# A change to a kernel

A Trainium2 kernel in raw Bass. Each change is traced through the code before it is run; then its result is given, and at the end why.

## The inputs

From the reference program:

~~~python
D_MODEL = 1024
BATCH = 1
SEQ = 512
DEPTH = 1
GRID_W = 64
CTX_LEN = 256
EPS = 1e-6
D_MIX = D_MODEL
D_GROUP = D_MIX // 4
CONV_A = 31
CHUNK_B = 128
HEADS_B = 4
HEAD_DIM_C = 64
HEADS_C = D_GROUP // HEAD_DIM_C
GROUPS_C = 2
STATE_C = 128
CONV_C = 5
CHUNK_C = 128
HEAD_DIM_D = 64
HEADS_D = D_GROUP // HEAD_DIM_D
LORA_W = 64
LORA_A = 64
LORA_G = 128
GN_EPS_D = 64e-5
N_KEYS = 128
N_EXPERTS = N_KEYS * N_KEYS
PEER_HEADS = 8
PEER_DK = 256
PEER_TOPK = 16
PEER_BLOCK = 128
C_XBC = D_GROUP + 2 * GROUPS_C * STATE_C
A_COLS = 2 * D_GROUP
B_COLS = 2 * D_GROUP
C_COLS = D_GROUP + C_XBC + 2 * HEADS_C
D_COLS = 3 * D_GROUP + 2 * LORA_W + 2 * LORA_A + LORA_G
OFF_B = A_COLS
OFF_C = OFF_B + B_COLS
OFF_D = OFF_C + C_COLS
IN_COLS = OFF_D + D_COLS
kernel_name = "hybrid_headgroup_diffusion_block"
~~~

The reference program's inputs, by name, type and shape:

~~~text
x: float32 [1, 512, 1024]
c: float32 [1, 1024]
ctx: float32 [1, 256, 1024]
c_ctx: float32 [1024]
ada_w: float32 [1, 1024, 6144]
ada_b: float32 [1, 6144]
norm_mix_g: float32 [1, 1024]
norm_ffn_g: float32 [1, 1024]
w_in: float32 [1, 1024, 3208]
w_out: float32 [1, 1024, 1024]
a_conv_w: float32 [1, 31, 256]
a_conv_b: float32 [1, 256]
a_ln_g: float32 [1, 256]
a_ln_b: float32 [1, 256]
b_ln_g: float32 [1, 256]
b_ln_b: float32 [1, 256]
b_ws: float32 [1, 4, 128, 128]
b_bs: float32 [1, 4, 128]
c_conv_w: float32 [1, 5, 768]
c_conv_b: float32 [1, 768]
c_dt_bias: float32 [1, 2, 4]
c_a_log: float32 [1, 2, 4]
c_d: float32 [1, 4]
c_norm_g: float32 [1, 256]
d_mu_prev: float32 [1, 1152]
d_mu_next: float32 [1, 1152]
d_w0: float32 [1, 2, 256]
d_w2: float32 [1, 2, 64, 256]
d_a0: float32 [1, 2, 256]
d_a2: float32 [1, 2, 64, 256]
d_g2: float32 [1, 128, 256]
d_k_k: float32 [1, 256]
d_k_a: float32 [1, 256]
d_r_k: float32 [1, 4, 64]
d_gn_g: float32 [1, 256]
d_gn_b: float32 [1, 256]
peer_wq: float32 [1, 1024, 2048]
peer_k1: float32 [1, 128, 128]
peer_k2: float32 [1, 128, 128]
peer_u: float32 [1, 16384, 1024]
peer_v: float32 [1, 16384, 1024]
final_g: float32 [1024]
~~~

## The kernel

This version passes the check below. Parts that the changes do not touch are left out, as marked.

~~~python
from contextlib import ExitStack
import numpy as np
import concourse.bass as bass
from concourse import mybir
F32 = mybir.dt.float32
U32 = mybir.dt.uint32
U8 = mybir.dt.uint8
ALU = mybir.AluOpType
ACT = mybir.ActivationFunctionType
AX = mybir.AxisListType
P = 128
D = 1024
KT = D // P
SEQ, CTX = 512, 256
NLAT, NCTX = SEQ // P, CTX // P
NTILE = NLAT + NCTX
TOK = SEQ + CTX
EPS = 1e-6
OFF_B, OFF_C, OFF_D = 512, 1024, 2056
TAPS_A, TAPS_C = 31, 5
HEADS = 4
LOGW = float(np.exp(-0.5))
PH, TOPK, NKEY, NEXP = 8, 16, 128, 16384
HEAD_PARTS = ((0, 2), (2, 3), (3, 4), (4, 5), (5, PH))
LEVELS = 7
COL_TILES = ([(128 * j, "a") for j in range(4)] + [(OFF_B + 128 * j, "u") for j in range(2)]
             + [(OFF_B + 256 + 128 * j, "v") for j in range(2)]
             + [(OFF_C + 256 + 128 * j, "c") for j in range(6)]
             + [(OFF_C + 128 * j, "z") for j in range(2)]
             + [(OFF_D + 128 * j, "d") for j in range(9)])
DT_AFTER = 13
BETWEEN = {(14, 0): ["a_tok"], (15, 0): ["dt_exp"], (16, 1): ["c_silu"], (17, 0): ["c_tok", "a_std"],
           (18, 0): ["a_back", "b_std"], (18, 1): ["c_decay"], (19, 0): ["b_mix"], (19, 1): ["G0", "state0"],
           (20, 0): ["state1"], (20, 1): ["Y0", "G1"], (21, 0): ["state2"], (21, 1): ["Y1", "G2"],
           (22, 0): ["state3"], (22, 1): ["Y2", "G3"], (23, 0): ["state4"], (23, 1): ["Y3"], (24, 0): ["state5"]}
ADA_HALVES = []
_count = {"ada_slot0": 32, "ada_slot1": 32, "w_slot3": 96, "x4": 32, "x5": 32}
for _m in range(16):
    _kb = (119, 111, 103, 95, 87)[_m % 5] if _m < 10 else (159, 167)[_m % 2]
    _name = list(_count)[_m % 5 if _m < 10 else _m % 2]
    _count[_name] += 16
    ADA_HALVES.append((_kb, _name, _count[_name]))
COLS = {}
_n = 0
for _name, _c in (("mixg", 8), ("acw", 62), ("acb", 2), ("alg", 2), ("alb", 2), ("ccw", 30), ("ccb", 6),
                  ("mup", 9), ("mun", 9), ("w0", 4), ("a0", 4), ("kk", 2), ("ka", 2), ("rk", 2),
                  ("gng", 2), ("gnb", 2), ("cng", 2)):
    COLS[_name] = (_n, _c)
    _n += _c
NCOL = _n
ROWS = {"blg": (0, 256), "blb": (256, 256), "dtb": (512, 8), "alog": (520, 8), "cd": (528, 4)}
NROW = 532
IDENT, LT, LE, GT, GE, NLT, NLE, NGT, NGE, ONES, BLK, KEY1, KEY2 = range(13)
NMAT = 11
def build_program(nc, A, out):
    ctx = ExitStack()
    with ctx:
        sem_cache = {}
        def sem(name):
            if name not in sem_cache:
                sem_cache[name] = ctx.enter_context(nc.semaphore(name))
            return sem_cache[name]
        arena = ctx.enter_context(nc.sbuf_tensor("arena", [P, 200 * 256], F32))
        levels = ctx.enter_context(nc.sbuf_tensor("levels", [P, 2 * LEVELS, P], U8))
        psum = ctx.enter_context(nc.psum_tensor("psum", [P, 8 * 512], F32))
        h_dram = nc.dram_tensor("h_scratch", (SEQ, D), F32, kind="Internal").ap()
        mod_dram = nc.dram_tensor("mod_scratch", (1, 8 * 512), F32, kind="Internal").ap()
        h2_dram = nc.dram_tensor("h2_scratch", (SEQ, D), F32, kind="Internal").ap()
        def at(kb, *shape):
            n = int(np.prod(shape))
            v = arena[:, int(kb * 256):int(kb * 256) + n]
            names = "abcd"[:len(shape)]
            if len(shape) == 1:
                return v
            return v.rearrange(f"p ({' '.join(names)}) -> p {' '.join(names)}",
                               **{k: s for k, s in zip(names, shape)})
        def bank(b, *shape):
            n = int(np.prod(shape)) if shape else 512
            v = psum[:, b * 512:b * 512 + n]
            if len(shape) < 2:
                return v
            names = "abcd"[:len(shape)]
            return v.rearrange(f"p ({' '.join(names)}) -> p {' '.join(names)}",
                               **{k: s for k, s in zip(names, shape)})
        mats = at(0, 14, P)
        mat = lambda i: mats[:, i, :]
        scanm = at(9, TOK)
        cols = at(12, NCOL)
        col = lambda name, j=0: cols[:, COLS[name][0] + j:COLS[name][0] + j + 1]
# ... lines 90 to 115 left out
        XN = [at(179 + 4 * i, D) for i in range(2)]
# ... lines 117 to 121 left out
        XT = at(87, KT, TOK)
# ... lines 123 to 129 left out
        Cx = at(171, 6, TOK)
        rows = at(189, NROW)
        bsb = at(191.5, 2, P)
        wsT = at(192.5, HEADS, P)
# ... lines 134 to 161 left out
        AR = [at(111 + 12 * d, 2, NTILE, 2, P) for d in range(2)]
# ... lines 163 to 165 left out
        KAR = [at(base[d], 2, 2, 256) for d in range(2)]
        BAR = [at(base[d] + 4, 2, 2, 256) for d in range(2)]
        NA = [at(base[d] + 8, 2, 2, P) for d in range(2)]
# ... lines 169 to 172 left out
        KB = [at(181 + 2 * d, 2, 256) for d in range(2)]
# ... lines 174 to 195 left out
        osq = at(190, D)
        s_all = at(64, NLAT, PH, 2, P)
        Ur = [at(32 + 4 * i, D) for i in range(8)]
        Vr = [at(k, D) for k in (13, 17, 21, 25, 188, 192, 196, 100)]
# ... lines 200 to 204 left out
        def own(name, shape, dt=F32):
            return ctx.enter_context(nc.sbuf_tensor(name, shape, dt))
        NH = NLAT * PH
# ... lines 208 to 215 left out
        diag = at(7, 2, P)
        idx_all = own("idx_all", [P, NH * 16], U32)
        act_all = at(9, NH * 16)
        top_all = at(11, NH * 16)
        idxU = own("idxU", [P, 2, 16], U32)
        idxV = own("idxV", [P, 2, 16], U32)
# ... lines 222 to 235 left out
            def __init__(self, eng, name):
                self.e, self.n, self.done = eng, 0, sem(f"{name}_done")
            def do(self, ins):
                self.n += 1
                ins.then_inc(self.done, 1)
            def sync(self):
                self.e.wait_ge(self.done, self.n)
            def step(self, ins):
                self.do(ins)
                self.sync()
# ... lines 246 to 249 left out
        def take(pe, name, b, readers=1):
            if owed[b]:
                pe.wait_ge(bank_free[b], owed[b])
            uses[b] += 1
            owed[b] += readers
            use_of[name] = (b, uses[b])
            return b
        def full(e, name):
            b, k = use_of[name]
            e.wait_ge(bank_full[b], k)
            return b
        def give(ins, b):
            ins.then_inc(bank_full[b], 1)
        block = ctx.enter_context(nc.Block())
        ORDER = [[0, 1, 2, 3, 4, 5], [1, 0, 5, 4, 3, 2]]
        fL = float(P)
        @block.tensor
        def _(pe):
            def mm(o, l, r, start=True, stop=True, **k):
                return pe.matmul(o, l, r, start=start, stop=stop, **k)
            def tr(o, i):
                return pe.transpose(o, i, mat(IDENT))
# ... lines 272 to 294 left out
            def a_tok():
                pe.wait_ge(sem("a_conv"), 1)
                for t in range(2):
                    b = take(pe, f"at{t}", 5 + t)
                    for i in range(NLAT):
                        last = tr(bank(b)[:, i * P:(i + 1) * P], Ah[:, t, i * P:(i + 1) * P])
                    give(last, b)
            def a_back():
                pe.wait_ge(sem("a_norm"), 1)
                for t in range(2):
                    b = take(pe, f"ab{t}", 6 + t)
                    for i in range(NLAT):
                        last = tr(bank(b)[:, i * P:(i + 1) * P], At[:, i, t * P:(t + 1) * P])
                    give(last, b)
            def b_mix():
                pe.wait_ge(sem("b_norm"), 1)
                for t in range(2):
                    b = take(pe, f"bm{t}", 4 + t)
                    for i in range(NLAT):
                        for hp in range(2):
                            h = 2 * t + hp
                            last = mm(bank(b)[64 * hp:64 * hp + 64, i * P:(i + 1) * P],
                                      vt[:, i, h * 64:(h + 1) * 64], wsT[:, h, :])
                    give(last, b)
            def c_tok():
                pe.wait_ge(sem("c_conv"), 1)
                for t in range(4):
                    for q in range(2):
                        b = take(pe, f"ct{t}{q}", 4 + (2 * t + q) % 4)
                        for gg in range(3):
                            g = 3 * q + gg
                            last = tr(bank(b)[:, gg * P:(gg + 1) * P], Cx[:, t, g * P:(g + 1) * P])
                        give(last, b)
            def c_decay():
                pe.wait_ge(sem("c_da"), 1)
                b = take(pe, "dec", 6)
                for m, which in enumerate((LE, GT, GE, LT, ONES)):
                    last = mm(bank(b)[:, m * 48:(m + 1) * 48], mat(which), das)
                give(last, b)
            def chunk_scores(i):
                b = take(pe, f"G{i}", 4 + i % 2)
                sl = slice(CTX + i * P, CTX + (i + 1) * P)
                for gr in range(2):
                    last = mm(bank(b)[:, gr * P:(gr + 1) * P], Cx[:, 2 + gr, sl], Cx[:, 4 + gr, sl])
                give(last, b)
                for d in range(2):
                    n = 2 * i + d
                    pe.wait_ge(sem("c_segrhs"), n + 1)
                    b = take(pe, f"seg{n}", 6 + d)
                    give(mm(bank(b), mat((GT, LT)[d]), seg[d].rearrange("p a b -> p (a b)")), b)
            def chunk_outputs(i):
                b = take(pe, f"yc{i}", 4 + i % 2)
                pe.wait_ge(sem("c_M"), 2 * i + 2)
                for h in range(HEADS):
                    for d in range(2):
                        last = mm(bank(b)[:, h * 64:(h + 1) * 64], Lm[d][:, h, :],
                                  xdt[d][:, i, h * 64:(h + 1) * 64], d == 0, d == 1)
                give(last, b)
            def chunk_state(step):
                for d in range(2):
# ... lines 355 to 362 left out
                    if step < NTILE - 1:
# ... lines 364 to 369 left out
                        give(last, b)
            def between(j, part):
                for name in BETWEEN.get((j, part), ()):
                    if name == "a_tok":
                        a_tok()
# ... lines 375 to 389 left out
            pe.wait_ge(sem("params"), 16 * 7)
            for j, (_, part) in enumerate(COL_TILES):
                w = wring[j % 4]
                pe.wait_ge(sem(f"w_slot{j % 4}"), 16 * (j // 4 + 1))
                b = take(pe, f"p{j}", j % 2)
                if part in "zv":
                    for i in range(NLAT):
                        for k in range(KT):
                            last = mm(bank(b)[:, i * P:(i + 1) * P], XT[:, k, CTX + i * P:CTX + (i + 1) * P],
                                      w[:, k, :], k == 0, k == KT - 1)
                else:
                    for k in range(KT):
                        last = mm(bank(b), w[:, k, :], XT[:, k, CTX:], k == 0, k == KT - 1)
                give(last, b)
                between(j, 0)
                if part in "cd":
                    b = take(pe, f"pc{j}", 2 + j % 2)
                    for k in range(KT):
# ... lines 408 to 417 left out
            def adaln_row(n):
                b = take(pe, f"adaB{n}", 6 + n % 2)
                for q in range(2):
                    _, loaded, count = ADA_HALVES[2 * n + q]
                    pe.wait_ge(sem(loaded), count)
                    for k in range(4):
                        last = mm(bank(b)[0:1, :], csil[:, 4 * q + k, 0:1], adaB[2 * n + q][:, k, :],
                                  q + k == 0, False)
                    last.then_inc(sem("adaB_used"), 1)
                pe.wait_ge(sem(f"adaB_bias{n % 2}"), 16 * (n // 2 + 1))
                give(mm(bank(b)[0:1, :], mat(ONES)[0:1, 0:1], mod_row[n % 2][0:1, :], False, True), b)
# ... lines 429 to 581 left out
            pe.wait_ge(sem("keys"), 32)
            for hh in range(16):
                w_loads = len(range(hh % 3, len(COL_TILES), 4))
                pe.wait_ge(sem(f"w_slot{hh % 3}"), 16 * (w_loads + hh // 3 + 1))
                for q in range(2):
                    b = take(pe, f"wp{hh}{q}", 2 + (2 * hh + q) % 4)
                    for j in range(4):
                        k = 4 * q + j
                        last = mm(bank(b)[:, j * P:(j + 1) * P], wqr[hh % 3][:, k * P:(k + 1) * P],
                                  mat(KEY1 + hh % 2))
                    give(last, b)
            pe.wait_ge(sem("w_out"), 16 * 3)
# ... lines 594 to 601 left out
            def transposed_rows(i):
                pe.wait_ge(sem("f_ready"), i + 1)
                for q in range(2):
                    b = take(pe, f"ft{i}{q}", 4 + q)
                    for j in range(4):
                        k = 4 * q + j
                        last = tr(bank(b)[:, j * P:(j + 1) * P], f_tok[:, i, k * P:(k + 1) * P])
                    give(last, b)
                pe.wait_ge(sem("fT_ready"), 2 * (i + 1))
            def scores(i, n):
                b = take(pe, f"s{i}{n}", 6 + n % 2)
                for k in range(KT):
                    last = mm(bank(b), fT[:, k, :], Wp[:, k, n * 512:(n + 1) * 512], k == 0, k == KT - 1)
                give(last, b)
# ... lines 616 to 618 left out
            for i in range(NLAT):
                b0 = 2 * (i % 2)
                for q in range(2):
                    take(pe, f"acc{i}{q}", b0 + q)
                    mm(bank(b0 + q), zmat, zrhs, True, False, skip_group_check=True)
                for part, (h0, h1) in enumerate(HEAD_PARTS):
                    with pe.Fori(0, h1 - h0) as hh:
                        n = i * PH + h0
                        for s in range(TOPK):
                            pe.wait_ge(sem("diag_ready"), hh * TOPK + (n * TOPK + s + 1))
                            pe.wait_ge(sem(f"v_slot{s % 8}"), hh * 32 + (n * 32 + 16 * (s // 8 + 1)))
                            mm(bank(b0), diag[:, s % 2, :], Vr[s % 8][:, 0:512], False, False, skip_group_check=True)
                            mm(bank(b0 + 1), diag[:, s % 2, :], Vr[s % 8][:, 512:], False, False,
                               skip_group_check=True).then_inc(sem("v_used"), 1)
                    if part < 4 and i + 1 < NLAT:
                        if part == 0:
                            transposed_rows(i + 1)
                        scores(i + 1, part)
                for q in range(2):
                    give(mm(bank(b0 + q), zmat, zrhs, False, True, skip_group_check=True), b0 + q)
        @block.sync
        def _(sp):
            def ld(dst, src, s):
                sp.dma_start(dst, src).then_inc(sem(s), 16)
# ... lines 643 to 653 left out
            for n in (2, 3):
                b, k = use_of[f"adaA{n - 2}"]
                sp.wait_ge(bank_full[b], k)
                ld(adaA[n % 2], A["ada_w"][n], f"ada_slot{n % 2}")
            ld(rows, A["rows"], "params")
            ld(bsb, A["bsb"], "params")
            ld(wsT, A["wsT"], "params")
# ... lines 661 to 670 left out
            for j in range(len(COL_TILES)):
                if j >= 4:
                    pr = COL_TILES[j - 4][1]
                    b, k = use_of[f"pc{j - 4}" if pr in "cd" else f"p{j - 4}"]
                    sp.wait_ge(bank_full[b], k)
                ld(wring[j % 4], A["w_in"][j], f"w_slot{j % 4}")
            for m in range(16):
# ... lines 678 to 684 left out
                elif m >= 5:
                    sp.wait_ge(sem("adaB_used"), m - 4 if m < 10 else m - 1)
                ld(adaB[m], A["ada_w"][4 + n][:, 4 * q:4 * q + 4, :], ADA_HALVES[m][1])
                if m == 1:
                    for row in range(2):
                        ld(mod_row[row][0:1, :], A["adab_b"][:, row, :], f"adaB_bias{row}")
                if q == 0 and n >= 2:
                    sp.wait_ge(sem("mod_saved"), 16 * (n - 1))
                    ld(mod_row[n % 2][0:1, :], A["adab_b"][:, n, :], f"adaB_bias{n % 2}")
                if q == 1 and n >= 1:
                    sp.wait_ge(sem("mod_row"), n)
                    sp.dma_start(mod_dram[:, (n - 1) * 512:n * 512], mod_row[(n - 1) % 2][0:1, :])\
# ... lines 697 to 702 left out
            sp.wait_ge(sem("d_rounds"), 1)
            for hh in range(16):
                if hh >= 3:
                    b, k = use_of[f"wp{hh - 3}1"]
                    sp.wait_ge(bank_full[b], k)
                ld(wqr[hh % 3], A["wqT"][hh], f"w_slot{hh % 3}")
            sp.wait_ge(sem("y_done"), 4)
            ld(w_o[:, 0:1, :], A["w_out"][:, 0:1, :], "w_out")
# ... lines 711 to 718 left out
            sp.wait_ge(sem("h2_saved"), 16 * NLAT)
            sp.wait_ge(sem("s_ready"), 4 * NLAT)
            ld(hfin, h2_dram.rearrange("(i p) d -> p i d", p=P), "hfin")
            ld(rowF, A["fin_g"], "hfin")
# ... lines 723 to 727 left out
        def _(e):
            a = Engine(e, "act")
            act = e.activation
            def free(b):
                e.sem_inc(bank_free[b], 1)
            def signal(name):
                e.sem_inc(sem(name), 1)
            nstd = [0]
            def std(o, i, scale, eps):
                nstd[0] += 1
                e.wait_ge(sem("var_ready"), nstd[0])
                a.step(act(o, i, ACT.Sqrt, scale=scale, bias=eps))
                signal("std_ready")
# ... lines 741 to 745 left out
            for g in range(NTILE):
                if g < NCTX:
                    e.wait_ge(sem(f"x{g}"), 16)
                else:
                    e.wait_ge(sem("h_sum"), g - 1)
                a.step(act(sqs, Xst[g], ACT.Square, accum_out=stat[:, g:g + 1]))
# ... lines 752 to 754 left out
            for g in range(NTILE):
                c = 1 if g < NCTX else 0
                for q in range(2):
                    b = full(e, f"xt{g}{q}")
# ... lines 759 to 764 left out
                    signal("xt_ready")
            def between(j, part):
                for name in BETWEEN.get((j, part), ()):
                    if name == "a_tok":
                        for t in range(2):
# ... lines 770 to 773 left out
                    elif name == "dt_exp":
                        e.wait_ge(sem("dt_abs"), 1)
                        a.step(act(tmp48b, tmp48b, ACT.Exp, scale=-1.0))
                        a.step(act(aneg, rows[:, 520:528], ACT.Exp))
                        signal("dt_exp")
                    elif name == "c_silu":
# ... lines 780 to 784 left out
                    elif name == "c_tok":
                        for t in range(4):
                            dst = (xs_t if t < 2 else B_t)
                            for q in range(2):
                                b = full(e, f"ct{t}{q}")
# ... lines 790 to 821 left out
            e.wait_ge(sem("params"), 16 * 7)
            for j, (_, part) in enumerate(COL_TILES):
                b = full(e, f"p{j}")
                if part == "a":
                    a.step(act(Araw[:, j, :], bank(b), ACT.Sigmoid if j >= 2 else ACT.Copy))
                elif part == "u":
                    a.step(act(ut[:, j - 4, :], bank(b), ACT.Copy))
                elif part in "zv":
                    t = (j - 6) if part == "v" else (j - 14)
                    dst = (vt if part == "v" else zt)[:, :, t * P:(t + 1) * P]
                    a.step(act(dst, bank(b, NLAT, P), ACT.Copy if part == "v" else ACT.Silu))
                elif part == "c":
                    a.step(act(Cp[:, j - 8, 262:774], bank(b), ACT.Copy))
                else:
                    a.step(act(Dp[:, j - 16, 259:771], bank(b), ACT.Copy))
                free(b)
                if part not in "cd":
                    signal("part_" + part)
                between(j, 0)
                if part in "cd":
                    b = full(e, f"pc{j}")
                    if part == "c":
                        a.step(act(Cp[:, j - 8, 2:258], bank(b)[:, 0:CTX], ACT.Copy))
                    else:
                        a.step(act(Dp[:, j - 16, 1:257], bank(b)[:, 0:CTX], ACT.Copy))
                    free(b)
                    signal("part_" + part)
                    between(j, 1)
            def adaln_row(n):
                b = full(e, f"adaB{n}")
                a.step(act(mod_row[n % 2][0:1, :], bank(b)[0:1, :], ACT.Copy))
                free(b)
                signal("mod_row")
# ... lines 855 to 868 left out
            for d in range(2):
# ... lines 870 to 894 left out
                a.step(act(qb[:, d], cv[:, :, :, P - 1], ACT.Exp, scale=-LOGW))
                for n, (src, sg) in enumerate(((Wx, -LOGW), (cen, -LOGW), (cen, LOGW)) if d == 0 else
                                              ((cen, LOGW), (Wx, LOGW), (Wx, -LOGW))):
                    if 3 * d + n:
# ... lines 899 to 920 left out
                        free(b)
                        signal(f"invR{d}")
                for d in range(2):
                    b = full(e, f"Z{r}{d}")
                    a.step(act(Zs[d], bank(b)[:, 0:256], ACT.Copy))
                    free(b)
                    signal(f"d_Z{d}")
                for d in range(2):
                    b = full(e, f"SA{r}{d}")
                    a.step(act(SAs[d], bank(b)[:, 0:256], ACT.Copy))
                    free(b)
                    signal(f"d_SA{d}")
            for t in range(2):
                b = full(e, f"gate{t}")
                a.step(act(gD[:, t, :], bank(b), ACT.Copy))
                free(b)
            signal("d_gate")
            std(lnst[:, 1, :], lnst[:, 0, :], 1.0 / 64, eps_c[:, 2:3])
            for t in range(2):
                b = full(e, f"db{t}")
                a.step(act(yT[:, 6 + t, :], bank(b), ACT.Identity, scale=col("gng", t), bias=col("gnb", t)))
                free(b)
            signal("d_back")
            for hh in range(16):
                for q in range(2):
                    b = full(e, f"wp{hh}{q}")
                    a.step(act(Wp[:, 4 * q:4 * q + 4, hh * P:(hh + 1) * P], bank(b, 4, P), ACT.Copy))
                    free(b)
            signal("wp_ready")
            for i in range(NLAT):
                e.wait_ge(sem("h2_ready"), i + 1)
                a.step(act(osq, hL[:, i, :], ACT.Square, accum_out=stat[:, i:i + 1]))
                a.step(act(stat[:, 8 + i:9 + i], stat[:, i:i + 1], ACT.Sqrt, scale=1.0 / D, bias=eps_c[:, 0:1]))
                signal("f_std")
            def transposed_rows(i):
                for q in range(2):
                    b = full(e, f"ft{i}{q}")
                    a.step(act(fT[:, 4 * q:4 * q + 4, :], bank(b, 4, P), ACT.Copy))
                    free(b)
                    signal("fT_ready")
            def scores(i, n):
                b = full(e, f"s{i}{n}")
                a.step(act(s_all[:, i, 2 * n:2 * n + 2, :, :].rearrange("p a b c -> p (a b c)"), bank(b), ACT.Copy))
                free(b)
                signal("s_ready")
            def gates(n):
                e.wait_ge(sem("u_used"), n * TOPK + TOPK)
                act(gel[:, :], dots[:, :], ACT.Gelu_apprx_tanh).then_inc(sem("gates"), 1)
                act(egate[:, :], top_all[:, bass.ds(n * 16, 16)], ACT.Exp, accum_out=esum[:, 0:1])\
                    .then_inc(sem("gates"), 1)
            def diagonals(n):
                e.wait_ge(sem("act_ready"), n + 1)
                act(act_cur[:, :], act_all[:, bass.ds(n * 16, 16)], ACT.Copy).then_inc(sem("cur"), 1)
                e.wait_ge(sem("cur"), n + 1)
                for s in range(TOPK):
                    if s >= 2:
                        e.wait_ge(sem("v_used"), n * TOPK + (s - 1))
                    act(diag[:, s % 2, :], mat(IDENT), ACT.Copy, scale=act_cur[:, s:s + 1])\
                        .then_inc(sem("diag_ready"), 1)
                e.wait_ge(sem("v_used"), n * TOPK + TOPK)
            transposed_rows(0)
            e.wait_ge(sem("h2_saved"), 16 * NLAT)
            e.wait_ge(sem("f_ready"), NLAT)
            for n in range(4):
                scores(0, n)
            for i in range(NLAT):
                for part, (h0, h1) in enumerate(HEAD_PARTS):
                    with e.Fori(0, h1 - h0) as hh:
                        n = i * PH + h0
                        gates(hh + n)
                        diagonals(hh + n)
                    if part < 4 and i + 1 < NLAT:
                        if part == 0:
                            transposed_rows(i + 1)
                        scores(i + 1, part)
                for q in range(2):
                    b = full(e, f"acc{i}{q}")
                    a.step(act(accS[:, i, q * 512:(q + 1) * 512], bank(b), ACT.Copy))
                    free(b)
                signal("acc_ready")
            for i in range(NLAT):
                e.wait_ge(sem("fin_sum"), i + 1)
                a.step(act(fsq, accS[:, i, :], ACT.Square, accum_out=stat[:, i:i + 1]))
                a.step(act(stat[:, 8 + i:9 + i], stat[:, i:i + 1], ACT.Sqrt, scale=1.0 / D, bias=eps_c[:, 0:1]))
                signal("fin_std")
        @block.gpsimd
        def _(e):
            e.iota(iota16[:, :], pattern=[[1, 16]], base=0, channel_multiplier=0,
                   allow_small_or_imprecise_dtypes=True).then_inc(sem("iota"), 1)
            e.memset(zmat, 0.0).then_inc(sem("iota"), 1)
            def indices(n, idx, par, copied, used):
                e.wait_ge(sem("idx_ready"), n + 1)
                if not isinstance(n, int) or n > 0:
                    e.sem_inc(sem("pool_tick"), 1)
                    e.wait_ge(sem(used), n * TOPK - 4)
                    e.sem_inc(sem("pool_tick"), 1)
                e.tensor_copy(idx[:, par, :], idx_all[:, bass.ds(n * 16, 16)]).then_inc(sem(copied), 1)
                e.wait_ge(sem(copied), n + 1)
                e.sem_inc(sem("pool_tick"), 1)
            def four_rows(n, g, idx, par, ring, slot, table, used):
                if g and not (isinstance(n, int) and n == 0 and g < 2):
                    e.wait_ge(sem(used), n * TOPK + (4 * g - 4))
                    e.sem_inc(sem("pool_tick"), 1)
                for s in range(4 * g, 4 * g + 4):
                    e.indirect_dma_start(ring[s % 8], None, table,
                                         bass.IndirectOffsetOnAxis(ap=idx[:, par, s:s + 1], axis=0))\
                        .then_inc(sem(f"{slot}{s % 8}"), 16)
            def u_rows(n, par, g):
                if g == 0:
                    indices(n, idxU, par, "idxU_copied", "u_used")
                four_rows(n, g, idxU, par, Ur, "u_slot", A["peer_u"], "u_used")
            def v_rows(n, par, g):
                if g == 0:
                    indices(n, idxV, par, "idxV_copied", "v_used")
                four_rows(n, g, idxV, par, Vr, "v_slot", A["peer_v"], "v_used")
            def rows(n, par):
                for g in range(4):
                    u_rows(n + 1, 1 - par, g)
                    v_rows(n, par, g)
            for g in range(4):
                u_rows(0, 0, g)
            rows(0, 0)
            with e.Fori(0, (NH - 2) // 2) as m:
                rows(2 * m + 1, 1)
                rows(2 * m + 2, 0)
            for g in range(4):
                v_rows(NH - 1, 1, g)
        @block.vector
        def _(e):
            v = Engine(e, "dve")
            def free(b):
                e.sem_inc(bank_free[b], 1)
            def signal(name):
                e.sem_inc(sem(name), 1)
            tt, ts, stt, cp = e.tensor_tensor, e.tensor_scalar, e.scalar_tensor_tensor, e.tensor_copy
            red = e.tensor_reduce
            nstd = [0]
            def bc(ap, shape):
                return ap.to_broadcast(shape)
            def reciprocal_std(stats):
                nstd[0] += 1
                signal("var_ready")
                e.wait_ge(sem("std_ready"), nstd[0])
                v.step(e.reciprocal(stats[1], stats[1]))
            def layer_norm(x, sq, stats, width, centred=True):
                shape = [P, x.shape[1], width]
                if centred:
                    v.step(red(stats[0], x, AX.X, ALU.add))
                    v.step(ts(stats[0], stats[0], 1.0 / width, None, ALU.mult))
                    v.step(tt(x, x, bc(stats[0].unsqueeze(2), shape), ALU.subtract))
                v.step(tt(sq, x, x, ALU.mult))
                v.step(red(stats[0], sq, AX.X, ALU.add))
                reciprocal_std(stats)
                v.step(tt(x, x, bc(stats[1].unsqueeze(2), shape), ALU.mult))
            for j, val in enumerate((EPS, 1e-12, 64e-5, 1e-5)):
                e.memset(eps_c[:, j:j + 1], val).then_inc(sem("eps"), 1)
            e.wait_ge(sem("csil"), 1)
            for k in range(KT):
                v.do(cp(silA[:, k, 0:64], bc(csil[:, k, 0:1], [P, 64])))
                v.do(cp(silA[:, k, 64:P], bc(csil[:, k, 1:2], [P, 64])))
            v.sync()
            signal("sil_a")
            for g in range(NCTX, NTILE):
                e.wait_ge(sem(f"x{g}"), 32)
                v.step(tt(Xst[g], Xst[g], Pst[g - 2], ALU.add))
                signal("h_sum")
            e.wait_ge(sem("adab"), 16)
            e.wait_ge(sem("x_std"), 1)
            v.step(e.reciprocal(stat[:, 8:8 + NTILE], stat[:, 8:8 + NTILE]))
            for g in range(2):
                v.step(ts(XN[g], Xst[g], stat[:, 8 + g:9 + g], None, ALU.mult))
                signal("xn")
            for n in range(4):
                b = full(e, f"adaA{n}")
                v.step(tt(modA[:, n, :], modA[:, n, :], bank(b), ALU.add))
                free(b)
                signal("mod_a")
            for n in range(4):
                b = full(e, f"mc{n}")
                v.step(cp(modcol[:, 4 * n:4 * n + 4, :], bank(b, 4, 2, 64)[:, :, :, 0]))
                free(b)
            v.step(ts(gcol, modcol[:, 8:16, :], 1.0, None, ALU.add))
            v.step(tt(gcol, gcol, bc(colr("mixg").unsqueeze(2), [P, 8, 2]), ALU.mult))
            signal("gcol")
            for g in range(2, NTILE):
                full(e, f"xt{g - 2}1")
                v.step(ts(XN[g % 2], Xst[g], stat[:, 8 + g:9 + g], None, ALU.mult))
                signal("xn")
            e.wait_ge(sem("h_saved"), 16 * NLAT)
            e.wait_ge(sem("xt_ready"), 2 * NTILE)
            e.wait_ge(sem("levels"), 16)
            v.step(cp(levels[:, :, :], levels_f))
# ... lines 1113 to 1121 left out
            for k in range(TAPS_A):
                for t in range(2):
                    w = cols[:, COLS["acw"][0] + 2 * k + t:COLS["acw"][0] + 2 * k + t + 1]
                    if k == 0:
                        v.do(ts(Ah[:, t, :], Apad[:, t, 0:SEQ], w, col("acb", t), ALU.mult, ALU.add))
                    else:
                        v.e.wait_ge(v.done, v.n - 1)
                        v.do(stt(Ah[:, t, :], Apad[:, t, k:k + SEQ], w, Ah[:, t, :], ALU.mult, ALU.add))
# ... lines 1130 to 1133 left out
            v.step(tt(tmp48.rearrange("p (g n) -> p g n", n=8), bank(b)[:, 0:48].rearrange("p (g n) -> p g n", n=8),
                      bc(rows[:, 512:520].unsqueeze(1), [P, NTILE, 8]), ALU.add))
            free(b)
            v.step(stt(tmp48b, tmp48, -1.0, tmp48, ALU.mult, ALU.max))
            signal("dt_abs")
            e.wait_ge(sem("part_c"), 6)
            for t in range(6):
                for k in range(TAPS_C):
# ... lines 1142 to 1144 left out
                    for o, i, n in ((0, 0, CTX), (CTX, 260, SEQ)):
                        dst, src = Cx[:, t, o:o + n], Cp[:, t, i + k:i + k + n]
                        if k == 0:
                            v.do(ts(dst, src, w, None, ALU.mult))
                        else:
                            v.do(stt(dst, src, w, dst, ALU.mult, ALU.add))
            v.sync()
# ... lines 1152 to 1161 left out
            layer_norm(vt, Bsq, st4, 256)
            v.step(tt(vt, vt, bc(rows[:, 0:256].unsqueeze(1), [P, NLAT, 256]), ALU.mult))
            v.step(tt(vt, vt, bc(rows[:, 256:512].unsqueeze(1), [P, NLAT, 256]), ALU.add))
            signal("b_norm")
            e.wait_ge(sem("dt_ln"), 1)
# ... lines 1167 to 1188 left out
            def decay_rhs(i):
                for d in range(2):
                    if i >= 1:
                        full(e, f"seg{2 * (i - 1) + d}")
                    v.step(tt(seg[d], bc(mat((LE, GE)[d]).unsqueeze(1), [P, HEADS, P]),
                              bc(dv(das, d)[:, NCTX + i, :].unsqueeze(2), [P, HEADS, P]), ALU.mult))
                    signal("c_segrhs")
# ... lines 1196 to 1208 left out
            def chunk_outputs(i):
                b = full(e, f"yc{i}")
                y = yC[:, i, :]
                v.step(cp(y, bank(b)[:, 0:256]) if i not in begun else tt(y, y, bank(b)[:, 0:256], ALU.add))
                begun.add(i)
                free(b)
            def chunk_state(step):
                for d in range(2):
                    g = ORDER[d][step]
                    if g >= NCTX:
                        y, new = yC[:, g - NCTX, :], g - NCTX not in begun
                        begun.add(g - NCTX)
                        b = full(e, f"yo{d}{g}")
                        v.step(tt(h64(y if new else Ctmp), h64(bank(b)[:, 0:256]),
                                  bc(dv(decs[:, 2 * d, :], d)[:, g, :].unsqueeze(2), [P, HEADS, 64]), ALU.mult))
                        free(b)
                        if not new:
                            v.step(tt(y, y, Ctmp, ALU.add))
                    if step < NTILE - 1:
                        b = full(e, f"cu{d}{step}")
                        if step == 0:
                            v.step(cp(Sc[d], bank(b)[:, 0:256]))
                        else:
                            v.step(tt(h64(Sc[d]), h64(Sc[d]),
                                      bc(dv(decs[:, 4, :], d)[:, g, :].unsqueeze(2), [P, HEADS, 64]), ALU.mult))
# ... lines 1234 to 1247 left out
            v.step(tt(heads(Csq), heads(xs_t)[:, NCTX:],
                      bc(rows[:, 528:532].unsqueeze(1).unsqueeze(3), [P, NLAT, HEADS, 64]), ALU.mult))
            v.step(tt(yC, yC, Csq, ALU.add))
            v.step(tt(yC, yC, zt, ALU.mult))
# ... lines 1252 to 1256 left out
            for t in range(9):
                for k, w in enumerate((mumid[:, t:t + 1], col("mup", t), col("mun", t))):
                    if k:
                        v.sync()
                    for o, i, n in ((0, 1, CTX), (CTX, 259, SEQ)):
                        sh = (0, -1, 1)[k]
                        dst, src = Dsh[:, t, o:o + n], Dp[:, t, i + sh:i + sh + n]
                        if k == 0:
                            v.do(ts(dst, src, w, None, ALU.mult))
                        else:
                            v.do(stt(dst, src, w, dst, ALU.mult, ALU.add))
            v.sync()
# ... lines 1269 to 1277 left out
            for d in range(2):
# ... lines 1279 to 1294 left out
                v.do(tt(Wx, cen, sw, ALU.subtract))
                v.step(cp(kds, kdA[:, :, CTX:]) if d == 0 else tt(kds, kds, kdA[:, :, CTX:], ALU.add))
                signal("d_cen")
                for n in range(3):
                    e.wait_ge(sem("d_ex"), 3 * d + n + 1)
                    if n < 2:
                        for t in range(2):
                            v.do(tt(AR[d][:, t, :, n, :], g6(kkA if n == 0 else r_)[:, t], g6(Ex)[:, t], ALU.mult))
                    else:
                        v.do(tt(Bt[d], aA, Ex, ALU.mult))
                        v.do(tt(Kt[d], kdA, Ex, ALU.mult))
                    v.sync()
                    signal("d_exused")
                signal("d_prep")
                pre, post = (qa, qb) if d == 0 else (qb, qa)
                for r in range(NTILE - 1):
                    v.do(tt(qs[:, d, :, r:r + 1], post[:, d, :, ORDER[d][r]:ORDER[d][r] + 1],
# ... lines 1312 to 1315 left out
            for r in range(NTILE):
# ... lines 1317 to 1359 left out
                for d in range(2):
                    g = ORDER[d][r]
                    b = full(e, f"YU{r}{d}")
                    if r < NTILE - 1:
# ... lines 1364 to 1367 left out
                        for t in range(2):
                            if r == 0:
                                v.do(cp(Zst[d][:, t, :], T1[d][:, t, :]))
                            else:
                                v.do(stt(Zst[d][:, t, :], Zst[d][:, t, :], qs[:, d, t, r:r + 1], T1[d][:, t, :],
                                         ALU.mult, ALU.add))
                        v.sync()
                        signal(f"d_state{d}")
                    if g >= NCTX:
                        first = (g - NCTX < 2) == (d == 0)
                        y = yD[:, g - NCTX, :]
                        v.step(cp(y, bank(b)[:, 0:256]) if first else tt(y, y, bank(b)[:, 0:256], ALU.add))
                    free(b)
            signal("d_rounds")
# ... lines 1382 to 1402 left out
            def ffn_input(i):
                e.wait_ge(sem("f_std"), i + 1)
                v.step(e.reciprocal(stat[:, 8 + i:9 + i], stat[:, 8 + i:9 + i]))
                v.step(stt(f_tok[:, i, :], hL[:, i, :], stat[:, 8 + i:9 + i], modB[:, 2, :], ALU.mult, ALU.mult))
                v.step(tt(f_tok[:, i, :], f_tok[:, i, :], modB[:, 1, :], ALU.add))
                signal("f_ready")
# ... lines 1409 to 1418 left out
                    ffn_input(i - 1)
            ffn_input(NLAT - 1)
            chain = sem("route_step")
            e.wait_ge(sem("iota"), 2)
            NEG = -3.0e38
            def route(n, m):
                k = [0]
                per = 28
                def step(ins):
                    k[0] += 1
                    ins.then_inc(chain, 1)
                    e.wait_ge(chain, m * per + k[0])
                    e.sem_inc(sem("route_tick"), 1)
                sv = s_all.rearrange("p i h a k -> p (i h a k)")
                step(cp(sc[:, :, :].rearrange("p a k -> p (a k)"), sv[:, bass.ds(n * 256, 256)]))
                for half in range(2):
                    step(e.max(v16[:, half, 0:8], sc[:, half, :]))
                    step(e.max_index(i16[:, half, 0:8], v16[:, half, 0:8], sc[:, half, :]))
                    step(e.match_replace(sc2[:, half, :], v16[:, half, 0:8], sc[:, half, :], NEG))
                    step(e.max(v16[:, half, 8:16], sc2[:, half, :]))
                    step(e.max_index(i16[:, half, 8:16], v16[:, half, 8:16], sc2[:, half, :]))
                step(tt(cand.rearrange("p (a b) -> p a b", a=16), bc(v16[:, 0, :].unsqueeze(2), [P, 16, 16]),
                        bc(v16[:, 1, :].unsqueeze(1), [P, 16, 16]), ALU.add))
                step(e.max(top16[:, 0:8], cand))
                step(e.max_index(pos[:, 0:8], top16[:, 0:8], cand))
                step(e.match_replace(cand2, top16[:, 0:8], cand, NEG))
                step(e.max(top16[:, 8:16], cand2))
                step(e.max_index(pos[:, 8:16], top16[:, 8:16], cand2))
                step(ts(posab[:, 0, :], pos[:, :], 4, None, ALU.logical_shift_right))
                step(ts(posab[:, 1, :], pos[:, :], 15, None, ALU.bitwise_and))
                step(cp(posf[:, :, :], posab[:, :, :]))
                step(cp(i16f[:, :, :], i16[:, :, :]))
                for half in range(2):
                    o3 = oh[:, half, :].rearrange("p (a b) -> p a b", a=16)
                    step(tt(o3, bc(posf[:, half, :].unsqueeze(2), [P, 16, 16]),
                            bc(iota16[:, :].unsqueeze(1), [P, 16, 16]), ALU.is_equal))
                    step(tt(o3, o3, bc(i16f[:, half, :].unsqueeze(1), [P, 16, 16]), ALU.mult))
                    step(red(sel[:, half, :], o3, AX.X, ALU.add))
                step(stt(idx_all[:, bass.ds(n * 16, 16)], sel[:, 0, :], float(NKEY), sel[:, 1, :], ALU.mult, ALU.add))
                ts(top_all[:, bass.ds(n * 16, 16)], top16[:, :], top16[:, 0:1], None, ALU.subtract)\
                    .then_inc(sem("idx_ready"), 1)
                assert k[0] == per, k[0]
            def dot_products(n, i):
                for s in range(TOPK):
                    e.wait_ge(sem(f"u_slot{s % 8}"), n * 32 + 16 * (s // 8 + 1))
                    e.tensor_tensor_reduce(Ur[s % 8], Ur[s % 8], f_tok[:, i, :], 1.0, 0.0, ALU.mult, ALU.add,
                                           dots[:, s:s + 1]).then_inc(sem("u_used"), 1)
            def weights(n):
                e.wait_ge(sem("gates"), n * 2 + 2)
                e.reciprocal(esum[:, 1:2], esum[:, 0:1]).then_inc(sem("inverse_sum"), 1)
                e.wait_ge(sem("inverse_sum"), n + 1)
                stt(act_all[:, bass.ds(n * 16, 16)], gel[:, :], esum[:, 1:2], egate[:, :], ALU.mult, ALU.mult)\
                    .then_inc(sem("act_ready"), 1)
            e.wait_ge(sem("s_ready"), 1)
            route(0, 0)
            route(1, 1)
            e.wait_ge(sem("s_ready"), 4)
            for i in range(NLAT):
                last = i == NLAT - 1
                with e.Fori(0, PH - 2) as h:
                    n = h + i * PH
                    dot_products(n, i)
                    weights(n)
                    route(n + 2, n + 2)
                if not last:
                    e.wait_ge(sem("s_ready"), 4 * (i + 2))
                    with e.Fori(0, 2) as h:
                        n = h + (i * PH + PH - 2)
                        dot_products(n, i)
                        weights(n)
                        route(n + 2, n + 2)
                if last:
                    for n in (NH - 2, NH - 1):
                        dot_products(n, i)
                        weights(n)
            e.wait_ge(sem("hfin"), 32)
            for i in range(NLAT):
                e.wait_ge(sem("acc_ready"), i + 1)
                v.step(tt(accS[:, i, :], accS[:, i, :], gate2, ALU.mult))
                v.step(tt(accS[:, i, :], accS[:, i, :], hfin[:, i, :], ALU.add))
                signal("fin_sum")
                e.wait_ge(sem("fin_std"), i + 1)
                v.step(e.reciprocal(stat[:, 8 + i:9 + i], stat[:, 8 + i:9 + i]))
                v.step(stt(hfin[:, i, :], accS[:, i, :], stat[:, 8 + i:9 + i], rowF, ALU.mult, ALU.mult))
                signal("out_tile")
def positions():
    grid_w = 64
    row = np.repeat(np.arange(SEQ // grid_w), grid_w).astype(np.float32)
    column = np.tile(np.arange(grid_w), SEQ // grid_w).astype(np.float32)
    q = D // 4
    freq = (10000.0 ** (-np.arange(q, dtype=np.float64) / q)).astype(np.float32)
    ar, ac = row[:, None] * freq, column[:, None] * freq
    return np.concatenate([np.sin(ar), np.cos(ar), np.sin(ac), np.cos(ac)], -1).astype(np.float32)
def constant_matrices():
    p, f = np.arange(P)[:, None], np.arange(P)[None, :]
    one = lambda c: c.astype(np.float32)
    m = [one(p == f), one(p < f), one(p <= f), one(p > f), one(p >= f),
         -one(p < f), -one(p <= f), -one(p > f), -one(p >= f), one(p >= 0) * one(f >= 0), one(p // 64 == f // 64)]
    lower = [((p >> (n + 1)) == (f >> (n + 1))) & ((p >> n) & 1 == 1) & ((f >> n) & 1 == 0) for n in range(LEVELS)]
    lv = np.stack(lower + [x.T for x in lower]).astype(np.float32)
    return np.ascontiguousarray(np.stack(m).transpose(1, 0, 2)), np.ascontiguousarray(lv.transpose(1, 0, 2))
def kernel(**inputs):
    import concourse.bacc as bacc
    from concourse.bass_utils import run_bass_kernel_spmd
    g = {k: np.asarray(v) for k, v in inputs.items()}
    def columns(a):
        return np.reshape(a, (-1, P)).T
    def over_partitions(a):
        return np.broadcast_to(np.reshape(a, (1,) + a.shape), (P,) + a.shape)
    w_in = g["w_in"][0]
    mats, levels = constant_matrices()
    ada_w = g["ada_w"][0].reshape(KT, P, 12, 512).transpose(2, 1, 0, 3)
    ada_b = g["ada_b"][0].reshape(12, 512)
    arrays = {
        "x": g["x"][0], "ctx": g["ctx"][0], "pos": positions(), "mats": mats, "levels": levels,
        "cc": np.stack([g["c"][0], g["c_ctx"]]).reshape(2, KT, P).transpose(2, 1, 0),
        "ada_w": ada_w, "adab_a": over_partitions(ada_b[0:4]), "adab_b": ada_b[4:12][None],
        "cols": np.concatenate([columns(a) for a in (
            g["norm_mix_g"], g["a_conv_w"], g["a_conv_b"], g["a_ln_g"], g["a_ln_b"], g["c_conv_w"], g["c_conv_b"],
            g["d_mu_prev"], g["d_mu_next"], g["d_w0"], g["d_a0"], g["d_k_k"], g["d_k_a"], g["d_r_k"],
            g["d_gn_g"], g["d_gn_b"], g["c_norm_g"])], axis=1),
        "rows": over_partitions(np.concatenate([g["b_ln_g"][0], g["b_ln_b"][0], g["c_dt_bias"][0].reshape(-1),
                                                g["c_a_log"][0].reshape(-1), g["c_d"][0]])),
        "bsb": np.repeat(g["b_bs"][0], 64, axis=0).reshape(2, P, P).transpose(1, 0, 2),
        "wsT": g["b_ws"][0].transpose(2, 0, 1),
        "wdt": w_in[:, OFF_D - 8:OFF_D].reshape(KT, P, 8).transpose(1, 0, 2),
        "w2": g["d_w2"][0].reshape(P, 256), "a2": g["d_a2"][0].reshape(P, 256), "g2": g["d_g2"][0],
        "w_in": np.stack([w_in[:, c:c + P].reshape(KT, P, P).transpose(1, 0, 2) for c, _ in COL_TILES]),
        "w_out": g["w_out"][0].reshape(KT, P, D).transpose(1, 0, 2),
        "wqT": g["peer_wq"][0].T.reshape(16, P, D), "k1T": g["peer_k1"][0].T, "k2T": g["peer_k2"][0].T,
        "ffn_g": over_partitions(g["norm_ffn_g"][0]), "fin_g": over_partitions(g["final_g"]),
        "peer_u": g["peer_u"][0], "peer_v": g["peer_v"][0],
    }
    nc = bacc.Bacc("TRN2", target_bir_lowering=False, num_devices=1)
    in_map, aps = {}, {}
    for name, a in arrays.items():
        a = np.ascontiguousarray(a)
        in_map[f"in_{name}"] = a
        aps[name] = nc.dram_tensor(f"in_{name}", a.shape, mybir.dt.from_np(a.dtype), kind="ExternalInput").ap()
    out = nc.dram_tensor("out_0", (SEQ, D), F32, kind="ExternalOutput").ap()
# ... lines 1559 to 1562 left out
~~~

## The check

Each version is built for the chip and then run in the instruction-level simulator with its race detector on. The run must end, and the outputs must be finite and agree with the reference within bounds. A version can fail by a data race, a semaphore race, a deadlock, NaN or inf, wrong values, a read of memory that it has not written, or a refusal by the build. The simulator fills memory that was never written with NaN and refuses most reads of bytes that still belong to an earlier tile.

## Change 1, to the kernel above

~~~diff
--- before.py
+++ after.py
@@ -21,7 +21,7 @@
 HEADS = 4
 LOGW = float(np.exp(-0.5))
 PH, TOPK, NKEY, NEXP = 8, 16, 128, 16384
-HEAD_PARTS = ((0, 2), (2, 3), (3, 4), (4, 5), (5, PH))
+HEAD_PARTS = ((0, 1), (1, 2), (2, 3), (3, 4), (4, PH))
 LEVELS = 7
 COL_TILES = ([(128 * j, "a") for j in range(4)] + [(OFF_B + 128 * j, "u") for j in range(2)]
              + [(OFF_B + 256 + 128 * j, "v") for j in range(2)]
@@ -983,16 +983,20 @@
             e.wait_ge(sem("f_ready"), NLAT)
             for n in range(4):
                 scores(0, n)
+            gates(0)
             for i in range(NLAT):
                 for part, (h0, h1) in enumerate(HEAD_PARTS):
-                    with e.Fori(0, h1 - h0) as hh:
+                    with e.Fori(0, h1 - h0 - (1 if i == NLAT - 1 and part == 4 else 0)) as hh:
                         n = i * PH + h0
-                        gates(hh + n)
+                        e.wait_ge(sem("act_ready"), hh + (n + 1))
+                        gates(hh + (n + 1))
                         diagonals(hh + n)
                     if part < 4 and i + 1 < NLAT:
                         if part == 0:
                             transposed_rows(i + 1)
                         scores(i + 1, part)
+                if i == NLAT - 1:
+                    diagonals(NH - 1)
                 for q in range(2):
                     b = full(e, f"acc{i}{q}")
                     a.step(act(accS[:, i, q * 512:(q + 1) * 512], bank(b), ACT.Copy))
@@ -1035,16 +1039,19 @@
                 four_rows(n, g, idxV, par, Vr, "v_slot", A["peer_v"], "v_used")
             def rows(n, par):
                 for g in range(4):
-                    u_rows(n + 1, 1 - par, g)
+                    u_rows(n + 2, par, g)
                     v_rows(n, par, g)
-            for g in range(4):
-                u_rows(0, 0, g)
+            for n in range(2):
+                for g in range(4):
+                    u_rows(n, n, g)
             rows(0, 0)
-            with e.Fori(0, (NH - 2) // 2) as m:
+            with e.Fori(0, (NH - 4) // 2) as m:
                 rows(2 * m + 1, 1)
                 rows(2 * m + 2, 0)
-            for g in range(4):
-                v_rows(NH - 1, 1, g)
+            rows(NH - 3, 1)
+            for n in range(2):
+                for g in range(4):
+                    v_rows(NH - 2 + n, n, g)
         @block.vector
         def _(e):
             v = Engine(e, "dve")
@@ -1481,11 +1488,11 @@
                     weights(n)
                     route(n + 2, n + 2)
                 if not last:
-                    e.wait_ge(sem("s_ready"), 4 * (i + 2))
                     with e.Fori(0, 2) as h:
                         n = h + (i * PH + PH - 2)
                         dot_products(n, i)
                         weights(n)
+                        e.wait_ge(sem("s_ready"), 4 * (i + 2))
                         route(n + 2, n + 2)
                 if last:
                     for n in (NH - 2, NH - 1):
~~~

### Trace

1. Hunks in order.
   - `HEAD_PARTS` becomes heads 0, 1, 2, 3 and 4..7. PE and ACT share it; it places `transposed_rows` and `scores` of tile i+1 (banks 4 to 7, `fT`, `s_all`).
   - ACT: `gates(0)` is hoisted. Each trip waits `act_ready`, runs `gates(n+1)`, then `diagonals(n)`. The last tile's part 4 loses a trip and `diagonals(NH - 1)` follows. Touched: `gel`, `egate`, `esum`, `dots`, `top_all`, `gates`, `u_used`.
   - Pool: U rows run two heads ahead of V rows. Touched: `idxU`, `Ur`, `u_slot`, the loop count and the tail.
   - DVE: the `s_ready` wait moves inside the two-trip loop, between `weights` and `route`.

2. Trip counts, with NH = 32. ACT, tiles 0 to 2: single trips for heads 0..3, then `Fori(0, 4)` for heads 4..7; the last trip of tile 0 runs `gates(8)` and `diagonals(7)`. Tile 3: part 4 is `Fori(0, 3)`, heads 28, 29, 30, running gates 29, 30, 31; then `diagonals(31)`. So gates run 0..31 once and diagonals 0..31 once, each in order. PE still runs `Fori(0, h1 - h0)`, which gives heads 28..31 in part 4. `diag_ready` reaches 512 on both sides. Counts agree.

3. Pool counts. Prologue: U heads 0 and 1 with parities 0 and 1. `rows(0, 0)` does U 2 and V 0. The loop has (32 - 4)//2 = 14 trips: m = 0 does rows 1 and 2, m = 13 does rows 27 and 28 (U 29 and 30). `rows(NH - 3, 1)` does U 31, V 29. The tail does V 30 with parity 0 and V 31 with parity 1. U covers 0..31 and V covers 0..31, in order, with parity equal to head mod 2 throughout. `idxU_copied` and `idxV_copied` therefore hold n+1 exactly where `e.wait_ge(sem(copied), n + 1)` asks for it.

4. Can U prefetch overwrite a slot not yet used? For head k, group 0 writes slots 0..3, last held by s = 8..11 of head k-1. `e.wait_ge(sem(used), n * TOPK - 4)` with n = k means 12 dot products of head k-1 are done. Group 1 waits 16k, group 2 waits 16k+4, group 3 waits 16k+8. Head 1: 12, 16, 20, 24; head 31: 492, 496, 500, 504. Every slot's previous reader has incremented `u_used`. Each slot's earlier DMA had landed before that reader, by the `u_slot` wait, so no two DMAs share a slot semaphore in flight. The Trainium skill's DMA page warns of exactly that sharing, and it is absent here.

5. Is `idxU[:, par]` overwritten while an indirect DMA still needs it? Its earlier owner is head k-2. `u_used` ≥ 16k-4 comes after all 16 dot products of head k-2, each behind its DMA's full count. Closed. V keeps its own unchanged rule with `v_used`.

6. Could moving `gates(n+1)` ahead overwrite inputs of `weights(n)`? ACT first does `e.wait_ge(sem("act_ready"), hh + (n + 1))`, and `act_ready` n+1 is incremented by the instruction that reads `gel`, `esum[:, 1:2]` and `egate`. The reciprocal reading `esum[:, 0:1]` precedes that through `inverse_sum`. So the overwrite is ordered. Also `weights(n)` waits `gates` ≥ 2n+2: gates(0) gives 2, and gates(1) can add only after `act_ready` 1, which follows that wait. No foreign increment can satisfy it.

7. `dots` has one buffer. DVE writes `dots` for n+1 only after `weights(n)` waited for `gates(n)`, so the Gelu read is done. `gates(n+1)` waits `u_used` ≥ 16(n+1)+16, all sixteen columns. `top_all` for head n+1 comes from `route(n+1)`, whose `idx_ready` leads through the Pool wait, the gather, `u_slot`, the dot product and `u_used` to ACT. Closed.

8. `act_cur` and `diag`: `diagonals(n)` ends on `v_used` ≥ 16n+16, so PE has consumed every diagonal and every scale read is done before the next `act_cur` write. Inserting `gates(n+1)` ahead touches neither buffer.

9. Does the deeper lookahead deadlock? Start: U 0 groups 2 and 3 need 4 and 8 of dot(0); U 1 group 2 needs 20, thus dot(1), thus `weights(0)`, thus `gates(0)`. `gates(0)` is hoisted before any diagonal, so it needs no V row. `route(2)` is free, and dot(1) runs. `rows(0)` then needs idx_ready 3 (`route(2)`), 28, 32; then 36 and 40, from dot(2), which needs `weights(1)` and `gates(1)`. ACT runs `gates(1)` before `diagonals(0)`, so V 0 is not needed first.

10. Middle trip, `rows(n)`: V n group 3 sits behind U n+2 group 3, which waits for 8 products of head n+2. That needs `gates(n+1)`, which ACT runs ahead of `diagonals(n)`, after `diagonals(n-1)` only. `diagonals(n-1)` needs V n-1, issued by the completed `rows(n-1)`. V n group 2 waits `v_used` 16n+4, needing `diagonals(n)` to start, which needs dot(n+1) complete; its rows were all issued by `rows(n-1)`. No cycle.

11. Tile boundary: `route(8)` follows `weights(6)` and needs `s_ready` 8. The fourth `scores(1, 3)` is issued after `diagonals(3)`, which needs V 3 from `rows(3)`, needing at most 8 products of dot(5). DVE reaches dot(5) without `route(8)`. `rows(5)` needs dot(7), after `route(8)`; by then head 3 can finish independently. The new part split also lets PE run the scores right after head 3. For n = 7 the same value 8 is already met. `gates(8)` needs dot(8), after `route(9)`, independent of `diagonals(7)`. Closed; tiles 1 and 2 shift by 8 heads.

12. `route(8)` reads `s_all` after the moved wait, since it stands directly before `route(n + 2, n + 2)`; earlier `route` calls stay inside tile i. The moved wait exposes no unready read.

13. PSUM: accumulators alternate banks 0/1 and 2/3; transposes use 4/5, scores 6/7, all through `take` and `free`. PE and ACT visit parts in the same order, so `transposed_rows(i + 1)` meets its `fT_ready` partner. `acc` copies wait `full`, after the closing matmul. No bank is met early.

14. The end: tile 3 has no scores. `hfin` loads after `s_ready` 16, which still means the last score is copied. `hfin`'s address is left out, but the wait is unchanged and still follows every read by `scores`. Pool's tail V 30 and 31 wait only on `v_used`; `gates(31)` needs dot(31), whose last U rows come in `rows(29)`. `diagonals(30)` and `diagonals(31)` then run. It terminates.

15. Weighing: no new operand type or buffer appears, and counts match on all engines. The riskiest change is the overwrite of `gel`, `egate` and `esum` one head early, closed by the added `act_ready` wait; next is the lookahead cycle, closed by `gates(hh + (n + 1))` standing before `diagonals(hh + n)`. The forecast is a pass.

Verdict before the run: it passes the check (chance of passing: 91 in 100).

### Result

The version passed the check.

## Why change 1 passed

A near version deadlocked:

~~~text
DeadlockException: Deadlock detected!
simulate(): machine quiescent with 19 timeline(s) still parked — deadlock:
  Core 0: PL waits for DVE, DVE waits for ACT, ACT waits for PE, PE waits for PL.
  The program has branches, so an instruction said to be still to come may never run.
  Core 0: PL is stuck at I-8698 (EventSemaphore, just before kernel.py:1029): u_used (Sem232) is 96 and must be >= 100. DVE I-13091 (ISA, kernel.py:1471) would add 1, but comes 4 instructions after I-11388, where DVE is stuck; 127 more instructions woul
~~~

From that version to this one:

~~~diff
--- before.py
+++ after.py
@@ -22,5 +22,5 @@
 LOGW = float(np.exp(-0.5))
 PH, TOPK, NKEY, NEXP = 8, 16, 128, 16384
-HEAD_PARTS = ((0, 2), (2, 3), (3, 4), (4, 5), (5, PH))
+HEAD_PARTS = ((0, 1), (1, 2), (2, 3), (3, 4), (4, PH))
 LEVELS = 7
 COL_TILES = ([(128 * j, "a") for j in range(4)] + [(OFF_B + 128 * j, "u") for j in range(2)]
@@ -1489,9 +1489,9 @@
                     route(n + 2, n + 2)
                 if not last:
-                    e.wait_ge(sem("s_ready"), 4 * (i + 2))
                     with e.Fori(0, 2) as h:
                         n = h + (i * PH + PH - 2)
                         dot_products(n, i)
                         weights(n)
+                        e.wait_ge(sem("s_ready"), 4 * (i + 2))
                         route(n + 2, n + 2)
                 if last:
~~~

The easiest place to break was the boundary between tiles 0 and 1. `route(8)` is the first routing call to read tile 1's scores, so it needs `s_ready` at 8, and Pool now issues U rows two heads ahead.

In the near version DVE waits for 8 before `dot_products(6, 0)`. With the old `(4, 5)` part, `scores(1, 3)` comes only after `diagonals(4)`, which needs all of V 4. Pool interleaves V 4 with U 6 in `rows(4)`. U 6 group 2 waits for 16·6 + 4 = 100, while dots 0 to 5 give 96. The message prints exactly `96 and must be >= 100` and the ring PL, DVE, ACT, PE, PL. That DVE stands at the `s_ready` wait is likely, since the message does not name it.

Two lines cut the ring here. `(3, 4)` puts the fourth scores after `diagonals(3)`. V 3 comes from `rows(3)`, which needs at most 88, within the 96. The moved `e.wait_ge(sem("s_ready"), 4 * (i + 2))` lets dot 6 and `weights(6)` go first, and only `route(8)` needs the scores. By the printed code either line alone would open the ring (not run).

The rule comes from the code: a wait must not stand before increments that its own producer needs. The message confirms the cycle.

On a chip. No chip run of this version is shown, and a pass in the simulator leaves that open.

The trace in hindsight. The forecast was right. Step 11 decided it: fourth scores after head 3, `rows(3)` needing 8 products of dot 5, and dot 5 reachable without `route(8)`. It does not work through the failing alternative, `rows(4)` with 100 against 96. Step 15 ranks the `gel` overwrite as riskiest, above this boundary.

Step 10, "after `diagonals(n-1)` only", is false: ACT also waits for `act_ready`, and `transposed_rows` and `scores` stand between heads at part ends. Step 14, "wait only on `v_used`", is false: `indices` also waits for `idx_ready` (31 and 32) and `idxV_copied`. Neither changes the result.

The pass settles the lookahead and boundary doubts for the simulator. Step 14 left the address of `hfin` open as a left-out line; its wait is unchanged.

To carry over. When a prefetch in one queue is made deeper, recheck at each tile boundary whether a consumer's wait stands before the increments that the prefetch needs, and whether the producer of that wait needs rows queued behind that prefetch.
